# Hybrid layer with dilated attention, gated convolution, gated merge and layer norm

A Trainium2 kernel in Tile, and a series of changes to it. Each change is traced through the code, then its result is given.

The kernel modulates `x_prompt` and `x_sample` with rows computed from `c_prompt`, `c_sample` and `w_c`, splits the result into high and low parts `hH` and `hL`, and multiplies both by split columns of `w_in`, three matmuls per contraction tile. Attention, convolution and sample work run as generators that `tick` and `step_lane` advance between the matmul units. A last loop over eight token chunks merges the two branches into `yH` and `yL`, applies `w_o`, adds the residual and normalises. Code order under `tc.manual_schedule()` fixes what each engine issues, while tracked reads and writes supply the semaphores. Tagged tiles share slots: "wc" has four, "pab" four, and each of y0 to y3 has one.

## The inputs

The reference program's inputs, by name, type and shape:

~~~text
x_prompt: float32 [1, 2048, 1024]
x_sample: float32 [8, 1, 1024]
c_prompt: float32 [1, 1024]
c_sample: float32 [8, 1024]
cache_kv_w128: float32 [8, 128, 2, 4, 128]
cache_kv_w512: float32 [8, 512, 2, 4, 128]
cache_kv_w2048: float32 [8, 1024, 2, 4, 128]
state_conv: float32 [8, 30, 512]
w_c: float32 [1024, 3072]
b_c: float32 [3072]
w_in: float32 [1024, 8704]
b_in: float32 [8704]
conv_w: float32 [31, 512]
conv_b: float32 [512]
conv_norm_g: float32 [512]
conv_norm_b: float32 [512]
w_pa: float32 [512, 1024]
w_pb: float32 [512, 1024]
w_o: float32 [1024, 1024]
ln_g: float32 [1024]
ln_b: float32 [1024]
~~~

## The kernel

This version passes the check below. Parts that the changes do not touch are left out, as marked.

~~~python
import math
from contextlib import ExitStack
import concourse.bass as bass
import concourse.tile as tile
from concourse import mybir
from concourse._compat import with_exitstack
F32 = mybir.dt.float32
F32R = mybir.dt.float32r
AF = mybir.ActivationFunctionType
OP = mybir.AluOpType
AX = mybir.AxisListType
PSUM = bass.MemoryType.PSUM
DRAM = bass.MemoryType.DRAM
P = 128
D = 1024
L = 2048
NB = 8
T = L + NB
KT = D // P
GROUPS = ((128, 1), (512, 4), (2048, 16))
NKEY = (128, 128, 64)
ALPHA = 2.0 ** 0.25
EPS = 1e-5
QSC = 128.0 ** -0.5
BIG = 1e30
UNITS = ((0, 0, 512), (1, 0, 512), (2, 0, 512), (3, 0, 256), (3, 256, 264))
C_Q, C_K, C_V, C_GA, C_UA, C_UG, C_GB, C_MA, C_MB = 0, 12, 24, 36, 40, 44, 48, 52, 60
K_ID, K_TB, K_SB, K_OH, K_END = 0, 128, 384, 707, 771
def slope(g, j):
    return 2.0 ** (-8.0 * (4 * g + j + 1) / 12.0)
def f32(ap):
    return ap.bitcast(F32)
@with_exitstack
def hybrid_layer(ctx: ExitStack, tc: tile.TileContext, I, O):
    nc = tc.nc
    ctx.enter_context(tc.manual_schedule())
    PE, ACT, DVE, POOL = nc.tensor, nc.scalar, nc.vector, nc.gpsimd
    def ld(out, in_):
        nc.sync.dma_start(out, in_)
    clock = {"pe": 0.0, "dve": 0.0}
    def cost(ap, per=1.17, fix=60):
        n = 1
        for s in ap.shape[1:]:
            n *= s
        clock["dve"] += (fix + per * n) / 1000.0
    def vts(out, a, s1, s2, op0, op1=None):
        cost(out, 0.8)
        if op1 is None:
            DVE.tensor_scalar(out, a, s1, None, op0=op0)
        else:
            DVE.tensor_scalar(out, a, s1, s2, op0=op0, op1=op1)
    def vtt(out, a, b, op):
        cost(out)
        DVE.tensor_tensor(out, a, b, op=op)
    def vstt(out, a, s, b, op0, op1):
        cost(out)
        DVE.scalar_tensor_tensor(out, a, s, b, op0=op0, op1=op1)
    def vred(out, a, op, negate=False):
        cost(a)
        DVE.tensor_reduce(out, a, axis=AX.X, op=op, negate=negate)
    def vcopy(out, a):
        cost(out, 1.0)
        DVE.tensor_copy(out, a)
    post = []
    def later(fn):
        post.append(fn)
    def flush():
        fns, post[:] = post[:], []
        for fn in fns:
            fn()
    cst = ctx.enter_context(tc.tile_pool(name="cst", bufs=1))
    hp = ctx.enter_context(tc.tile_pool(name="hp", bufs=1))
    dp = ctx.enter_context(tc.tile_pool(name="dp", bufs=1, space=DRAM))
    wa = ctx.enter_context(tc.tile_pool(name="wa", bufs=2))
    psA_cm = tc.tile_pool(name="psA", bufs=1, space=PSUM)
    psA = psA_cm.__enter__()
    def ps(tag, shape=(P, 512)):
        bufs = {"pm": 3, "S": 2, "PT": 2, "U": 1}[tag]
        return psA.tile(list(shape), F32, name="ps_" + tag, tag=tag, bufs=bufs)
    kc = cst.tile([P, K_SB], F32, name="kc")
# ... lines 81 to 83 left out
    mhalf = cst.tile([P, 1], F32, name="mhalf")
    DVE.memset(mhalf, -0.5)
    orow = [dp.tile([L, 3, 130], F32, name=f"orow{j}") for j in range(4)]
    og_d = dp.tile([4, P, T], F32, name="og_d")
    cg_d = dp.tile([4, P, T], F32, name="cg_d")
    tm_d = dp.tile([8, P, T], F32, name="tm_d")
    tn_d = dp.tile([8, P, T], F32, name="tn_d")
    smp_d = dp.tile([3, 3, 32, P], F32, name="smp_d")
    gate_d = dp.tile([9, D], F32, name="gate_d")
    def h_tiles(x, n, c0=0):
        return [hp.tile([P, KT, 512 if c < 3 else 520], F32R, name=f"h{c}{x}", tag=f"h{c}{x}") for c in range(c0, c0 + n)]
    raws, wts = {}, {}
    def w_load(col):
        r = wa.tile([P, 1056], F32, name="raw", tag="raw")[:, :D].rearrange("p (k n) -> p k n", n=P)
        ld(r, I["w_in"][:, col * P:(col + 1) * P].rearrange("(k p) n -> p k n", p=P))
        raws[col] = r
    def w_split(col):
        r = raws.pop(col)
        wH = wa.tile([P, KT, P], F32R, name="wH", tag="wH")
        wL = wa.tile([P, 1056], F32R, name="wL", tag="wL")[:, :D].rearrange("p (k n) -> p k n", n=P)
        ACT.activation(wH, r, AF.Copy)
        POOL.tensor_tensor(wL, r, f32(wH), op=OP.subtract)
        wts[col] = (wH, wL)
    seq = [("ma", 0, 0)]
    for j in range(4):
        for g in range(3):
            seq += [("v", g, j), ("k", g, j), ("q", g, j)]
        if j:
            seq.append(("ga", j - 1, 0))
    seq += [("ma", 1, 0), ("ma", 2, 0)]
    n_attn = len(seq)
    for i in range(4):
        seq += [("ua", i, 0), ("ug", i, 0)]
        seq += [("ma", 3 + 2 * i, 0), ("ma", 4 + 2 * i, 0)] if i < 2 else [("ma", 7, 0), ("mb", 0, 0)] if i == 2 else []
    seq += [("mb", i, 0) for i in range(1, 8)]
    seq += [("ga", 3, 0), ("gb", 0, 0), ("gb", 1, 0)]
    n_mid = len(seq)
    seq += [("gb", 2, 0), ("gb", 3, 0)]
    def col_of(t):
        kind, a, b = t
        if kind in "qkv":
            return {"q": C_Q, "k": C_K, "v": C_V}[kind] + 4 * a + b
        return {"ga": C_GA, "ua": C_UA, "ug": C_UG, "gb": C_GB, "ma": C_MA, "mb": C_MB}[kind] + a
    st_cm = tc.tile_pool(name="st", bufs=1, side="right")
    st = st_cm.__enter__()
    ctok = st.tile([9, D], F32, name="ctok", tag="ctok")
    nc.scalar.dma_start(ctok[0:1, :], I["c_prompt"])
    nc.scalar.dma_start(ctok[1:9, :], I["c_sample"])
    order = [(b, h, k) for b in range(4) for h in range(2) for k in range(2)]
    wcs, xs = {}, {}
    def wc_load(b, h, k):
        wcs[b, h, k] = st.tile([P, 4, 256], F32, name="wc", tag="wc", bufs=4)
        ld(wcs[b, h, k], I["w_c"][k * 512:(k + 1) * 512, h * D + b * 256:h * D + (b + 1) * 256].rearrange("(k p) n -> p k n", p=P))
    def x_load(tt):
        xs[tt] = st.tile([P, D], F32, name="xs", tag="xs", bufs=8)
        ld(xs[tt], I["x_prompt"][0, tt * P:(tt + 1) * P, :])
    for hk in order[:4]:
        wc_load(*hk)
    for tt in range(4):
        x_load(tt)
    bnat = st.tile([92, P], F32, name="bnat")
    nc.scalar.dma_start(bnat[0:68, :], I["b_in"].rearrange("(n p) -> n p", p=P))
    nc.scalar.dma_start(bnat[68:92, :], I["b_c"].rearrange("(n p) -> n p", p=P))
    cwn = st.tile([34, 512], F32, name="cwn")
    nc.scalar.dma_start(cwn[0:31, :], I["conv_w"])
    for r, nm in enumerate(("conv_b", "conv_norm_g", "conv_norm_b")):
        nc.scalar.dma_start(cwn[31 + r:32 + r, :], I[nm].rearrange("(o n) -> o n", o=1))
    cT = cst.tile([P, KT, 9], F32, name="cT")
    cHL = st.tile([P, KT, 18], F32R, name="cHL")
    pc = ps("PT", (P, KT, 9))
    for kt in range(KT):
        PE.transpose(pc[:, kt, :], ctok[:, kt * P:(kt + 1) * P], ident[:9, :9])
    DVE.tensor_copy(cT, pc)
    ACT.activation(cHL[:, :, 0:9], cT, AF.Copy)
    DVE.tensor_tensor(cHL[:, :, 9:18], cT, f32(cHL[:, :, 0:9]), op=OP.subtract)
    bT = cst.tile([P, 92], F32, name="bT")
    pb = ps("U", (P, 92))
    PE.transpose(pb, bnat, ident[:92, :92])
    DVE.tensor_copy(bT, pb)
    hbT = cst.tile([P, 68], F32, name="hbT")
    DVE.tensor_scalar(hbT, bT[:, 0:68], 0.5, None, op0=OP.mult)
    qbT = cst.tile([P, 12], F32, name="qbT")
    DVE.tensor_scalar(qbT, bT[:, 0:12], QSC, None, op0=OP.mult)
    cwT = cst.tile([P, 4, 34], F32, name="cwT")
    pw = ps("U", (P, 4, 34))
    for i in range(4):
        PE.transpose(pw[:, i, :], cwn[:, i * P:(i + 1) * P], ident[:34, :34])
    DVE.tensor_copy(cwT, pw)
    cgb = cst.tile([P, 4, 2], F32, name="cgb")
    DVE.tensor_scalar(cgb, cwT[:, :, 32:34], 0.5, None, op0=OP.mult)
    cgb4 = cst.tile([P, 4, 2], F32, name="cgb4")
    DVE.tensor_scalar(cgb4, cwT[:, :, 32:34], 0.25, None, op0=OP.mult)
    wcH = [hp.tile([P, 4, 4, 256], F32R, name=f"wcH{x}", tag=f"h{3 - x}H") for x in range(2)]
    wcL = [hp.tile([P, 4, 4, 256], F32R, name=f"wcL{x}", tag=f"h{3 - x}L") for x in range(2)]
    modT = cst.tile([P, 2, KT, 9], F32, name="modT")
    mbias = cst.tile([P, 2, KT], F32, name="mbias")
    DVE.tensor_copy(mbias[:, 0, :], bT[:, 68:68 + KT])
    DVE.tensor_scalar(mbias[:, 1, :], bT[:, 68 + KT:68 + 2 * KT], 1.0, None, op0=OP.add)
    shT, s1T = modT[:, 0], modT[:, 1]
    def mod_split(b):
        for i in range(4 * b, 4 * b + 4):
            w = wcs.pop(order[i])
            H, Lo = wcH[b % 2][:, i % 4], wcL[b % 2][:, i % 4]
            ACT.activation(H, w, AF.Copy)
            (POOL if i % 3 == 2 else DVE).tensor_tensor(Lo, w, f32(H), op=OP.subtract)
            if i + 4 < len(order):
                wc_load(*order[i + 4])
    def mod_products(b, pmod):
        for x in range(4):
            o = pmod[:, (x // 2) * 256:(x // 2 + 1) * 256]
            for y in range(4):
                kt = 4 * (x % 2) + y
                PE.matmul(o, cHL[:, kt, :], wcH[b % 2][:, x, y, :], start=kt == 0, stop=False, skip_group_check=True)
                PE.matmul(o[0:9], cHL[:, kt, 0:9], wcL[b % 2][:, x, y, :], start=False, stop=kt == KT - 1,
                          skip_group_check=True)
    def mod_finish(b, pmod):
        mrow = st.tile([18, 512], F32, name="mrow", tag="ctok")
        DVE.tensor_copy(mrow, pmod)
        pt = ps("PT", (P, 2, 2, 18))
        for x in range(4):
            PE.transpose(pt[:, x // 2, x % 2, :], mrow[:, x * P:(x + 1) * P], ident[:18, :18])
        m = modT[:, :, 2 * b:2 * b + 2, :]
        DVE.tensor_tensor(m, pt[:, :, :, 0:9], mbias[:, :, 2 * b:2 * b + 2][:, :, :, None].to_broadcast([P, 2, 2, 9]), op=OP.add)
        DVE.tensor_tensor(m, m, pt[:, :, :, 9:18], op=OP.add)
    hH, hL = h_tiles("H", 2), h_tiles("L", 2)
    h_low = []
    def h_step(c, kt):
        px = ps(("S", "PT")[kt % 2])
        for i in range(4):
            PE.transpose(px[:, i * P:(i + 1) * P], xs[4 * c + i][:, kt * P:(kt + 1) * P], ident)
        H, Lo = hH[c][:, kt, 0:512], hL[c][:, kt, 0:512]
        tmp = st.tile([P, 512], F32, name="htmp", tag="htmp", bufs=4)
        DVE.tensor_scalar(tmp, px, s1T[:, kt, 0:1], shT[:, kt, 0:1], op0=OP.mult, op1=OP.add)
        ACT.activation(H, tmp, AF.Copy)
        if h_low:
            h_low.pop()()
        eng = DVE if (8 * c + kt) % 3 == 2 else POOL
        h_low.append(lambda: eng.tensor_tensor(Lo, tmp, f32(H), op=OP.subtract))
        if kt == KT - 1:
            for i in range(4):
                xs.pop(4 * c + i)
    def h_samples():
        xsm = st.tile([9, D], F32, name="xsm", tag="ctok")[:NB]
        ld(xsm, I["x_sample"].rearrange("b s d -> b (s d)"))
        px = ps("U", (P, KT, NB))
        for kt in range(KT):
            PE.transpose(px[:, kt, :], xsm[:, kt * P:(kt + 1) * P], ident[:NB, :NB])
        tmp = st.tile([P, KT, NB], F32, name="hs")
        DVE.tensor_tensor(tmp, px, s1T[:, :, 1:9], op=OP.mult)
        DVE.tensor_tensor(tmp, tmp, shT[:, :, 1:9], op=OP.add)
        ACT.activation(hH[3][:, :, 512:520], tmp, AF.Copy)
        DVE.tensor_tensor(hL[3][:, :, 512:520], tmp, f32(hH[3][:, :, 512:520]), op=OP.subtract)
    sqkv = {n: cst.tile([P, 3, 32], F32, name="s" + n) for n in "qkv"}
    sga = cst.tile([P, 4, NB], F32, name="sga")
    us = cst.tile([P, 4, NB], F32, name="us")
    oT = cst.tile([P, 4, NB], F32, name="oT")
    def products(p, col, c, n0, n, kt):
        wH, wL = wts[col]
        for x, (a, b) in enumerate(((wH, hH), (wH, hL), (wL, hH))):
            PE.matmul(p[:, :n], a[:, kt, :], b[c][:, kt, n0:n0 + n], start=kt == 0 and x == 0, stop=kt == KT - 1 and x == 2)
    pend = []
    def settle():
        fns, pend[:] = pend[:], []
        for fn in fns:
            fn()
    def unit(col, c, n0, n, ev, late=False):
        p = ps("pm")
        for kt in range(KT):
            products(p, col, c, n0, n, kt)
        clock["pe"] += 24 * n / 2400.0
        settle()
        if late:
            pend.append(lambda: ev(p, c, n0, n))
        else:
            ev(p, c, n0, n)
    def permuted(dst, g, c, n0, n):
        if g == 0:
            return dst[:, c * 512 + n0:c * 512 + n0 + n]
        if g == 1:
            v = dst.rearrange("p (r c i) -> p r c i", r=4, c=4)
            return v[:, :, c, n0 // 4:(n0 + n) // 4].rearrange("p r i -> p i r")
        v = dst.rearrange("p (r i) -> p r i", r=16)
        t0 = c * 512 + n0
        return v[:, :, t0 // 16:(t0 + n) // 16].rearrange("p r i -> p i r")
    def ev_qkv(kind, g, j, dst):
        idx = 4 * g + j
        col = {"q": C_Q, "k": C_K, "v": C_V}[kind] + idx
        bias = qbT[:, idx:idx + 1] if kind == "q" else bT[:, col:col + 1]
        sc = QSC if kind == "q" else 1.0
        def ev(p, c, n0, n):
            npr = min(n, 512 * (c + 1) - 512 * c - n0)
            src = p[:, :npr]
            if g:
                src = src.rearrange("p (i r) -> p i r", r=4 if g == 1 else 16)
            ACT.activation(permuted(dst, g, c, n0, npr), src, AF.Identity, bias=bias, scale=sc)
            if n > npr:
                ACT.activation(sqkv[kind].rearrange("p g (b j) -> p g b j", j=4)[:, g, :, j], p[:, npr:n], AF.Identity,
                               bias=bias, scale=sc)
        return ev
    def ev_merge(dst_d, d, col, pool, tag="ev", bufs=2):
        def ev(p, c, n0, n):
            e = pool.tile([P, 512], F32, name="ev", tag=tag, bufs=bufs)
            ACT.activation(e[:, :n], p[:, :n], AF.Tanh, bias=hbT[:, col:col + 1], scale=0.5)
            later(lambda: ld(dst_d[d, :, c * 512 + n0:c * 512 + n0 + n], e[:, :n]))
        return ev
    def ev_ga(j, pool, otp):
        col = C_GA + j
        def ev(p, c, n0, n):
            npr = min(n, 512 - n0)
            th = pool.tile([P, 512], F32, name="th", tag="th", bufs=1)
            ACT.activation(th[:, :n], p[:, :n], AF.Tanh, bias=hbT[:, col:col + 1], scale=0.5)
            e = pool.tile([P, 512], F32, name="ev", tag="ev", bufs=2)
            ACT.activation(e[:, :n], p[:, :n], AF.Identity, bias=bT[:, col:col + 1])
            if n > npr:
                vstt(sga[:, j, :], th[:, npr:n], 1.0, e[:, npr:n], OP.add, OP.mult)
            po = otp(c, n0, npr)
            vtt(e[:, :npr], e[:, :npr], po, OP.mult)
            vstt(e[:, :npr], th[:, :npr], 1.0, e[:, :npr], OP.add, OP.mult)
            later(lambda: ld(og_d[j, :, c * 512 + n0:c * 512 + n0 + npr], e[:, :npr]))
        return ev
    def batches(g):
        if g == 0:
            return [[(n, n > 0) for n in range(2 * b, 2 * b + 2)] for b in range(8)]
        if g == 1:
            out = [[(4 * r, False) for r in range(4)]]
            for c in range(1, 4):
                for r in (0, 2):
                    out.append([(4 * r + c, True), (4 * (r + 1) + c, True)])
            return out
        return [[(r, False) for r in range(4 * b, 4 * b + 4)] for b in range(4)]
    def orow_ap(g, j, blks):
        b0, nb = blks[0][0], len(blks)
        if g == 0:
            return orow[j][:].rearrange("(n q) g x -> q n g x", q=P)[:, b0:b0 + nb, g, :]
        if g == 1:
            v = orow[j][:].rearrange("(c q r) g x -> c q r g x", c=4, r=4)
            r0, c0 = b0 // 4, b0 % 4
            return v[c0, :, r0:r0 + nb, g, :]
        return orow[j][:].rearrange("(q r) g x -> q r g x", r=16)[:, b0:b0 + nb, g, :]
    def attention(g, j, hi, Q, K, V):
# ... lines 324 to 326 left out
        def segs(blks):
            o, s = [], 0
            for b, prev in blks:
                o.append((b, prev, s))
                s += 2 if prev else 1
            return o
        def s_qk(i):
            S = ps("S", (P, 4, P))
# ... lines 335 to 339 left out
            X = ra.tile([P, 4, P], F32, name="X", tag="X", bufs=2)
            mz = ra.tile([P, 4, 2], F32, name="mz", tag="mz", bufs=4)
# ... lines 342 to 357 left out
        def s_tr(i):
            X, mz = stt[i]
            ns = sum(2 if p else 1 for _, p in bts[i])
            pt = ps("PT", (P, 4, P))
            for s in range(ns):
                PE.transpose(pt[:, s, :], X[:, s, :], ident)
            clock["pe"] += 0.11 * ns
            Y = ra.tile([P, 4, P], F32, name="Y", tag="Y", bufs=2)
            ACT.activation(Y[:, :ns, :], pt[:, :ns, :], AF.Copy)
            stt[i][0] = Y
        def s_pv(i):
            Y, mz = stt.pop(i)
            nb = len(bts[i])
            U = ps("U", (P, 4, P))
# ... lines 372 to 377 left out
            Uo = ra.tile([P, 4, 130], F32, name="Uo", tag="Uo", bufs=2)
# ... lines 379 to 392 left out
    def kv_out(which, g, j, r0, nr):
        if g == 0:
            return O["kv_w128_prompt"][0, :, which, j, :][:, None, :]
        if g == 1:
            return O["kv_w512_prompt"][0, :, which, j, :].rearrange("(i r) d -> i r d", r=4)[:, r0:r0 + nr, :]
        return O["kv_w2048_prompt"][0, :, which, j, :].rearrange("(i r) d -> i r d", r=16)[:, r0:r0 + nr, :]
    def k_rows(g, j, K):
        grp = {0: [[15]], 1: [[3, 7, 11, 15]], 2: [list(range(4 * i, 4 * i + 4)) for i in range(4)]}[g]
        for i, bl in enumerate(grp):
            pt = ps("PT", (P, 4, P))
            for s, b in enumerate(bl):
                PE.transpose(pt[:, s, :], K[:, b * P:(b + 1) * P], ident)
            Y = ra.tile([P, 4, P], F32, name="Y", tag="Y", bufs=2)
            nb = len(bl)
            vcopy(Y[:, :nb, :], pt[:, :nb, :])
            later(lambda Y=Y, i=i, nb=nb: ld(kv_out(0, g, j, 4 * i if g == 2 else 0, nb), Y[:, :nb, :]))
            yield
    def v_rows(g, j, vT, V):
        for i in range(4):
            pt = ps("PT", (P, 4, P))
            for s in range(4):
                PE.transpose(pt[:, s, :], vT[:, (4 * i + s) * P:(4 * i + s + 1) * P], ident)
            vcopy(V[:, 4 * i:4 * i + 4, :], pt)
            if i % 2:
                if i == 3:
                    bl = {0: slice(15, 16), 1: slice(3, 16, 4), 2: slice(0, 16)}[g]
                    later(lambda: ld(kv_out(1, g, j, 0, {0: 1, 1: 4, 2: 16}[g]), V[:, bl, :]))
                yield
    def combiner(j, bufs, pool):
        ov = orow[j][:].rearrange("(n q) g x -> q n (g x)", q=P)
        part = {}
        def load(c):
            o = bufs[c % 2].rearrange("p (n g x) -> p n g x", n=4, g=3)
            ld(o.rearrange("p n g x -> p n (g x)"), ov[:, 4 * c:4 * c + 4, :])
            part[c] = o
        def work(c):
            o = part[c]
            sm = pool.tile([P, 32], F32, name="cs", tag="cs", bufs=2)
            M, R = sm[:, 0:4], sm[:, 4:8]
            F = sm[:, 8:20].rearrange("p (n g) -> p n g", g=3)
            Z = sm[:, 20:32].rearrange("p (n g) -> p n g", g=3)
# ... lines 434 to 446 left out
        def out(c, n0, npr):
            po = ps("S")
            for i in range(npr // P):
                PE.transpose(po[:, i * P:(i + 1) * P], part[c][:, n0 // P + i, 0, 0:P], ident)
            clock["pe"] += 0.44
            return po[:, :npr]
# ... lines 453 to 455 left out
    def mark(gen, *names):
        yield from gen
        done.update(names)
    def step_lane():
        while lane:
            try:
                next(lane[0])
                return True
            except StopIteration:
                lane.pop(0)
        return False
    def guard(name):
        while name not in done:
            flush()
            assert step_lane() or name in done, name
    conv_lane = []
    def ga_tile(i, j, bufs, pool, ticks):
# ... lines 473 to 476 left out
        for k, (c, n0, n) in enumerate(UNITS):
            unit(C_GA + j, c, n0, n, ev, late=True)
            if n0 == 0:
                work(c)
# ... lines 481 to 487 left out
    def conv_step():
        while conv_lane:
            try:
                next(conv_lane[0])
                return True
            except StopIteration:
                conv_lane.pop(0)
        if ("conv", 3) in done and "tail" not in done:
            done.add("tail")
            lane.append(mark(conv_samples(), "csamp"))
            lane.append(conv_norm())
        return False
    def tick():
        flush()
        step_lane()
        clock["dve"] = max(clock["dve"], clock["pe"] - 8)
        while clock["dve"] < clock["pe"]:
            if not conv_step():
                break
    def prefetch(i, k):
        if k == 1 and i + 1 < len(seq):
            w_split(col_of(seq[i + 1]))
            if i + 2 < len(seq):
                w_load(col_of(seq[i + 2]))
    col = col_of(seq[0])
    ev = ev_merge(tm_d, 0, col, st, "htmp", 4)
    steps = [(c, kt) for c in range(4) for kt in range(KT)]
    pcur = []
    def first_products(s):
        c, kt = steps[s]
        parts = [(n0, n) for cc, n0, n in UNITS if cc == c]
        if kt == 0:
            pcur[:] = [ps("pm") for _ in parts]
        for p, (n0, n) in zip(pcur, parts):
            products(p, col, c, n0, n, kt)
        if kt == KT - 1:
            flush()
            for p, (n0, n) in zip(pcur, parts):
                ev(p, c, n0, n)
            prefetch(0, c)
    at = 0
    mod_split(0)
    w_load(col)
    for b in range(4):
        pmod = ps("S", (18, 512))
        mod_products(b, pmod)
        if b < 3:
            mod_split(b + 1)
        mod_finish(b, pmod)
        if b == 0:
            w_split(col)
        h_step(0, 2 * b)
        h_step(0, 2 * b + 1)
        while at < 2 * b:
            first_products(at)
            at += 1
    w_load(col_of(seq[1]))
    for tt in range(4, 12):
        x_load(tt)
    hH += h_tiles("H", 2, 2)
    hL += h_tiles("L", 2, 2)
    for s in range(KT, len(steps)):
        h_step(*steps[s])
        if s == 2 * KT:
            h_samples()
            for tt in range(12, 16):
                x_load(tt)
        first_products(at)
        at += 1
    h_low.pop()()
    while at < len(steps):
        first_products(at)
        at += 1
    flush()
    st_cm.__exit__(None, None, None)
    ra_cm = tc.tile_pool(name="ra", bufs=2, side="right")
    ra = ra_cm.__enter__()
    hd = {n: ra.tile([P, L], F32, name="hd_" + n, tag="hd_" + n, bufs=1) for n in ("k0", "k1", "q", "v")}
    Vn = ra.tile([P, 16, P], F32, name="hd_V", tag="hd_V", bufs=1)
    for i in range(1, n_attn):
        kind, a, b = seq[i]
        col = col_of(seq[i])
        g, j = a, b
        hi = 3 * j + g
# ... lines 572 to 601 left out
        if kind == "q":
            lane.append(attention(g, j, hi, hd["q"], hd[f"k{hi % 2}"], Vn))
            lane.append(mark(k_rows(g, j, hd[f"k{hi % 2}"]), ("krows", hi)))
    while step_lane():
        flush()
    flush()
    ra_cm.__exit__(None, None, None)
    r4 = ctx.enter_context(tc.tile_pool(name="r4", bufs=1, side="right"))
    rb_cm = tc.tile_pool(name="rb", bufs=1, side="right")
    rb = rb_cm.__enter__()
    stg = rb.tile([P, 2 * D], F32, name="stg")
    ys = {}
    def ytile(i, dt=F32):
        return r4.tile([P, 2112], dt, name=f"y{i}", tag=f"y{i}")
    def evt(tag="ev", bufs=2):
        return r4.tile([P, 528], F32, name=tag, tag=tag, bufs=bufs)
    def rows_bcast(ap, n):
        return ap.rearrange("(o n) -> o n", o=1).to_broadcast([n, ap.shape[0]])
    def s_attn():
        y2, y3 = ytile(2), ytile(3)
        nat = [y2[:32, 384 * n:384 * (n + 1)].rearrange("p (g d) -> p g d", g=3) for n in range(3)]
        SC = y2[:, 1152:1248].rearrange("p (g r) -> p g r", g=3)
        PT = y2[:, 1248:1344].rearrange("p (g r) -> p g r", g=3)
        Sr = y2[:32, 1344:1667]
        SB = y2[:32, 1667:1990]
        ms = y2[:32, 1990:1998]
        OH = y2[:, 2000:2064].rearrange("p (b m) -> p b m", b=NB)
# ... lines 629 to 643 left out
        def rows(g, w, b0, nb):
            v = caches[g][b0:b0 + nb, 0:NKEY[g] * GROUPS[g][1]:GROUPS[g][1], w, :, :]
            return v.rearrange("b r j d -> r b (j d)")
        def k_load(i):
            g, bp = work[i]
            h = i % 2
            kk = y3[:NKEY[g], h * D:(h + 1) * D]
            ld(kk.rearrange("p (b x) -> p b x", b=2), rows(g, 0, 2 * bp, 2))
            qq = stg[:NKEY[g], h * D:(h + 1) * D]
            ld(qq, rows_bcast(smp_d[0, g, 8 * bp:8 * bp + 8, :].rearrange("r d -> (r d)"), NKEY[g]))
            return kk, qq
# ... lines 655 to 663 left out
        def v_load(b):
            t = (y3, stg)[b % 2][:, 0:1536].rearrange("p (g x) -> p g x", g=3)
            for g in range(3):
                ld(t[:NKEY[g], g:g + 1, :], rows(g, 1, b, 1))
            return t
# ... lines 669 to 693 left out
        for b in range(NB):
            t = vt.pop(0)
            for g in range(3):
# ... lines 697 to 701 left out
                else:
                    POOL.tensor_tensor(v, v, pg, op=OP.mult)
            POOL.tensor_tensor(t[:, 0, :], t[:, 0, :], t[:, 1, :], op=OP.add)
            POOL.tensor_tensor(t[:64, 0, :], t[:64, 0, :], t[:64, 2, :], op=OP.add)
            yield
            PE.matmul(po, OH[:, b, :], t[:, 0, :], start=b == 0, stop=b == NB - 1)
# ... lines 708 to 722 left out
        def g_load(kt):
            t = stg[:, (kt % 2) * D:(kt % 2 + 1) * D]
            ld(t, I["w_c"][kt * P:(kt + 1) * P, 2 * D:3 * D])
            return t
        nxt = [g_load(0), g_load(1)]
        yield
        for kt in range(KT):
            w = nxt.pop(0)
            for n in range(2):
                PE.matmul(pg[n], cT[:, kt, :], w[:, n * 512:(n + 1) * 512], start=kt == 0, stop=kt == KT - 1)
            clock["pe"] += 1.72
            if kt + 2 < KT:
                nxt.append(g_load(kt + 2))
            yield
        for n in range(2):
            vtt(gr[:, n * 512:(n + 1) * 512], pg[n], bcg[:, n * 512:(n + 1) * 512], OP.add)
        vts(gr, gr, 0.5, None, OP.mult)
        later(lambda: ld(gate_d[:], gr))
        yield
    def u_rows(i, u):
        pt = ps("PT", (30, 256))
        PE.transpose(pt[:, 0:P], u[:, L:L + 30], ident)
        PE.transpose(pt[:NB, P:2 * P], us[:, i, :], ident)
        e = stg[:30, 256 * i:256 * (i + 1)]
        vcopy(e[:, 0:P], pt[:, 0:P])
        vcopy(e[:NB, P:2 * P], pt[:NB, P:2 * P])
        later(lambda: ld(O["conv_prompt"][0, :, i * P:(i + 1) * P], e[:, 0:P]))
        later(lambda: ld(O["conv_sample"][:, 29, i * P:(i + 1) * P], e[:NB, P:2 * P]))
        yield
    def conv(i, u):
        if i >= 2:
            guard("samples")
        y = ys[i] = ytile(i)
        cw = cwT[:, i, :]
        M = 1536
        vts(y[:, :M], u[:, 0:M], cw[:, 0:1], cw[:, 31:32], OP.mult, OP.add)
        ACT.activation(y[:, M:L], u[:, M:L], AF.Identity, bias=cw[:, 31:32], scale=cw[:, 0:1])
        yield
        for t in range(1, 31):
            vstt(y[:, :M], u[:, t:t + M], cw[:, t:t + 1], y[:, :M], OP.mult, OP.add)
            tmp = evt("th", 1)
            for h in range(2):
                o = slice(M + 256 * h, M + 256 * (h + 1))
                th = tmp[:, 256 * h:256 * (h + 1)]
                ACT.activation(th, u[:, o.start + t:o.stop + t], AF.Copy, scale=cw[:, t:t + 1])
                POOL.tensor_tensor(y[:, o], y[:, o], th, op=OP.add)
            yield
        done.add(("conv", i))
    def conv_samples():
        ld(O["conv_sample"][:, 0:29, :], I["state_conv"][:, 1:30, :])
        sv = stg[:120, D:2 * D].rearrange("p (h n) -> p h n", h=2)
        ld(sv, I["state_conv"].rearrange("(h b) t n -> (b t) h n", h=2))
        yield
        for i in range(4):
            pt = ps("PT", (P, 240))
            for h in range(2):
                PE.transpose(pt[:, 120 * h:120 * (h + 1)], sv[:, h, i * P:(i + 1) * P], ident[:120, :120])
            pv = pt.rearrange("p (b t) -> p b t", t=30)
            tmp = stg[:, 240 * (i % 2):240 * (i % 2 + 1)].rearrange("p (b t) -> p b t", t=30)
            vtt(tmp, pv, cwT[:, i, 0:30][:, None, :].to_broadcast([P, NB, 30]), OP.mult)
            yo = ys[i][:, L:T]
            vred(yo, tmp, OP.add)
            vstt(yo, us[:, i, :], cwT[:, i, 30:31], yo, OP.mult, OP.add)
            vts(yo, yo, cwT[:, i, 31:32], None, OP.add)
            yield
    def rstd_of(sm, m):
        POOL.tensor_scalar(sm[:m, 2:3], sm[:m, 1:2], EPS, None, op0=OP.add)
        POOL.tensor_tensor(sm[:m, 2:3], sm[:m, 2:3], mhalf[:m], op=OP.pow)
        vstt(sm[:m, 3:4], sm[:m, 0:1], -1.0, sm[:m, 2:3], OP.mult, OP.mult)
    def conv_norm():
        nrm = rb.tile([P, 2080], F32, name="nrm", tag="u", bufs=2)[:, :2048].rearrange("p (t n) -> p t n", t=4)
        for c in range(5):
            tt = [(c * 512 + P * k, P) for k in range(4)] if c < 4 else [(L, NB)]
            nt, n = (4, 512) if c < 4 else (1, NB)
            for k, (t0, m) in enumerate(tt):
# ... lines 798 to 800 left out
                sm = r4.tile([P, 4], F32, name="lnm", tag="lnm", bufs=4)
                st6 = r4.tile([P, 6], F32, name="ln6", tag="ln6", bufs=2)
# ... lines 803 to 805 left out
                rstd_of(sm, m)
                ACT.activation(nrm[:m, k, :], px[:m], AF.Identity, bias=sm[:m, 3:4], scale=sm[:m, 2:3])
                clock["pe"] += 0.44
                if k % 2:
# ... lines 810 to 812 left out
            for i in range(4):
                pt = ps("PT")
                for k, (t0, m) in enumerate(tt):
                    PE.transpose(pt[:, k * P:k * P + m], nrm[:m, k, i * P:(i + 1) * P], ident[:m, :m])
                clock["pe"] += 0.44
                th = evt("th", 1)
                ACT.activation(th[:, :n], pt[:, :n], AF.Tanh, bias=cgb[:, i, 1:2], scale=cgb[:, i, 0:1])
                yv = ys[i][:, c * 512:c * 512 + n]
                vts(yv, pt[:, :n], cgb4[:, i, 0:1], cgb4[:, i, 1:2], OP.mult, OP.add)
                vstt(yv, th[:, :n], 1.0, yv, OP.add, OP.mult)
                if i % 2:
                    yield
            done.add(("ln", c))
    def ev_glu(kind, i, col, u):
        def ev(p, c, n0, n):
            npr = min(n, 512 - n0)
            uv = u[:, 30 + c * 512 + n0:30 + c * 512 + n0 + npr]
            if kind == "ua":
                ACT.activation(uv, p[:, :npr], AF.Identity, bias=hbT[:, col:col + 1], scale=0.5)
                if n > npr:
                    ACT.activation(us[:, i, :], p[:, npr:n], AF.Identity, bias=hbT[:, col:col + 1], scale=0.5)
                return
            th = evt()
            ACT.activation(th[:, :n], p[:, :n], AF.Tanh, bias=hbT[:, col:col + 1], scale=0.5)
            vstt(uv, th[:, :npr], 1.0, uv, OP.add, OP.mult)
            if n > npr:
                vstt(us[:, i, :], th[:, npr:n], 1.0, us[:, i, :], OP.add, OP.mult)
        return ev
    def ev_gb(i, col):
        def ev(p, c, n0, n):
            th = evt("th", 1)
            t0 = c * 512 + n0
            ACT.activation(th[:, :n], p[:, :n], AF.Tanh, bias=hbT[:, col:col + 1], scale=0.5)
            e = evt()
            vstt(e[:, :n], p[:, :n], bT[:, col:col + 1], ys[i][:, t0:t0 + n], OP.add, OP.mult)
            vstt(e[:, :n], th[:, :n], 1.0, e[:, :n], OP.add, OP.mult)
            later(lambda: ld(cg_d[i, :, t0:t0 + n], e[:, :n]))
        return ev
    lane.append(mark(s_attn(), "samples"))
    utile = {}
    for i in range(n_attn, n_mid):
        kind, a, _ = seq[i]
        col = col_of(seq[i])
        if kind == "ua":
# ... lines 857 to 860 left out
            u = utile[a] = rb.tile([P, 2080], F32, name="u", tag="u", bufs=2)
# ... lines 862 to 867 left out
        elif kind == "ga":
# ... lines 869 to 871 left out
            ub = rb.tile([P, 2080], F32, name="cmb", tag="u", bufs=2)
# ... lines 873 to 898 left out
    rc = ctx.enter_context(tc.tile_pool(name="rc", bufs=1, side="right"))
    oH, oL, bH, bL = (rc.tile([P, 4, 264], F32R, name=n) for n in ("oH", "oL", "bH", "bL"))
    gs = rc.tile([NB, D], F32, name="gs")
    wC = {}
    pieces = []
    for nm, k0, tag in (("w_pa", 0, 0), ("w_pb", 0, 1), ("w_o", 0, 2), ("w_o", 4, 3)):
        for k in range(4):
            pieces.append((nm, k0 + k, tag, k))
    wst = [ytile(0), ytile(1)]
    praw = [wa.tile([P, 1056], F32, name="raw", tag="raw")[:, :D] for _ in range(2)]
    praw += [wst[(x // 2) % 2][:, (x % 2) * D:(x % 2 + 1) * D] for x in range(14)]
    def p_load(x):
        nm, kt, tag, k = pieces[x]
        ld(praw[x], I[nm][kt * P:(kt + 1) * P, :])
    def p_split(x):
        nm, kt, tag, k = pieces[x]
        if k == 0:
            wC[tag] = (hp.tile([P, 4, D], F32R, name=f"wc{tag}H", tag=f"h{tag}H"),
                       hp.tile([P, 4, D], F32R, name=f"wc{tag}L", tag=f"h{tag}L"))
        H, Lo = (t[:, k, :] for t in wC[tag])
        ACT.activation(H, praw[x], AF.Copy)
        (DVE if k % 2 else POOL).tensor_tensor(Lo, praw[x], f32(H), op=OP.subtract)
        if x >= 2 and x + 4 < len(pieces):
            p_load(x + 4)
    ocr = {}
    def oc_load(cc, z):
        t0, n = 256 * cc, 256 if cc < 7 else 264
        r = ocr[z] = rc.tile([P, 4, 264], F32, name="ocr", tag="ocr")
        ld(r[:, :, :n], (og_d, cg_d)[z][:].rearrange("j p t -> p j t")[:, :, t0:t0 + n])
    def oc_split(cc, z):
        n = 256 if cc < 7 else 264
        (H, Lo), r = ((oH, oL), (bH, bL))[z], ocr.pop(z)
        ACT.activation(H[:, :, :n], r[:, :, :n], AF.Copy)
        (DVE, POOL)[z].tensor_tensor(Lo[:, :, :n], r[:, :, :n], f32(H[:, :, :n]), op=OP.subtract)
    def m_load(cc, h):
        t0, n = 256 * cc, 256 if cc < 7 else 264
        out = []
        for src in (tm_d, tn_d):
            t = wa.tile([P, 1056], F32, name="mrg", tag=("raw", "wL")[h]).rearrange("p (d n) -> p d n", d=4)
            ld(t[:, :, :n], src[4 * h:4 * h + 4, :, t0:t0 + n].rearrange("d p t -> p d t"))
            out.append(t)
        return out
    w_split(col_of(seq[n_mid + 1]))
    evs = [ev_gb(a, C_GB + a) for a in (2, 3)]
    for x in range(6):
# ... lines 944 to 952 left out
            if x == "m_load":
                mg = m_load(0, 0)
            elif isinstance(x, int):
                p_split(x)
            else:
                (oc_load if "load" in x else oc_split)(0, int(x[-2]))
    flush()
    psA_cm.__exit__(None, None, None)
    psC = ctx.enter_context(tc.tile_pool(name="psC", bufs=4, space=PSUM))
    yH, yL = ytile(2, F32R), ytile(3, F32R)
    yH, yL = (t.rearrange("p (d n) -> p d n", d=8) for t in (yH, yL))
    yc2, yc3 = ytile(0), ytile(1)
    gate, lng, lnb = yc2[:, 0:D], yc2[:, D:2 * D], yc3[:, 0:D]
    xbuf = [wa.tile([P, D], F32, name="xr", tag="wH") for _ in range(2)] + [yc3[:, D:2 * D]]
    toks = [(t * P, P) for t in range(16)] + [(L, NB)]
    xt = {}
    def xr_load(t):
        t0, m = toks[t]
        b = xbuf[t % 3][:m]
        ld(b, I["x_prompt"][0, t0:t0 + m, :] if m == P else I["x_sample"].rearrange("b s d -> b (s d)"))
        xt[t] = b
    def epilogue(t, py):
        t0, m = toks[t]
        x = xt.pop(t)
        gt = gate if m == P else gs
        st = r4.tile([P, 2, 6], F32, name="st", tag="st", bufs=2)
        sm = r4.tile([P, 4], F32, name="lnm", tag="lnm", bufs=4)
        for h in range(2):
            hs = slice(h * 512, (h + 1) * 512)
            tmp = evt("th", 1)
            vtt(tmp[:m, :512], py[h][:m], gt[:m, hs], OP.mult)
            vstt(x[:, hs], x[:, hs], ALPHA, tmp[:m, :512], OP.mult, OP.add)
            DVE.bn_stats(st[:m, h, :], x[:, hs])
        DVE.bn_aggr(sm[:m, 0:2], st[:m])
        rstd_of(sm, m)
        ACT.activation(x, x, AF.Identity, bias=sm[:m, 3:4], scale=sm[:m, 2:3])
        for h in range(2) if t >= 15 else (None,):
            hs = slice(0, D) if h is None else slice(h * 512, (h + 1) * 512)
            eng = DVE if h == 0 else POOL
            eng.tensor_tensor(x[:, hs], x[:, hs], lng[:m, hs], op=OP.mult)
            eng.tensor_tensor(x[:, hs], x[:, hs], lnb[:m, hs], op=OP.add)
        dst = O["y_prompt"][0, t0:t0 + m, :] if m == P else O["y_sample"].rearrange("b s d -> b (s d)")
        def store():
            ld(dst, x)
            if t + 3 < len(toks):
                xr_load(t + 3)
        later(store)
    for cc in range(8):
        n = 256 if cc < 7 else 264
        mgn = []
        for d in range(8):
            pp = [psC.tile([P, 512], F32, name="pab", tag="pab") for _ in range(2)]
            for p, (H, Lo), wt in ((pp[0], (oH, oL), wC[0]), (pp[1], (bH, bL), wC[1])):
                i = 0
                for kt in range(4):
                    wH, wL = (w[:, kt, d * P:(d + 1) * P] for w in wt)
                    for a, b in ((wH, H), (wH, Lo), (wL, H)):
                        PE.matmul(p[:, :n], a, b[:, kt, :n], start=i == 0, stop=i == 11)
                        i += 1
            e1, e2 = evt(), pp[1]
            tm, tn = mg[2 * (d // 4)][:, d % 4, :n], mg[2 * (d // 4) + 1][:, d % 4, :n]
            vstt(e1[:, :n], tm, 1.0, pp[0][:, :n], OP.add, OP.mult)
            vstt(e2[:, :n], tn, 1.0, pp[1][:, :n], OP.add, OP.mult)
            vtt(e1[:, :n], e1[:, :n], e2[:, :n], OP.add)
            ACT.activation(yH[:, d, :n], e1[:, :n], AF.Copy)
            vtt(yL[:, d, :n], e1[:, :n], f32(yH[:, d, :n]), OP.subtract)
            if cc == 0 and d < 3:
                p_split(13 + d)
                if d == 0:
# ... lines 1022 to 1037 left out
        for t in [2 * cc, 2 * cc + 1] if cc < 7 else [16, 14, 15]:
            c0 = toks[t][0] - 256 * cc
            m = toks[t][1]
            py = [psC.tile([P, 512], F32, name="py", tag="py") for _ in range(2)]
# ... lines 1042 to 1049 left out
_INS = ["x_prompt", "x_sample", "c_prompt", "c_sample", "cache_kv_w128", "cache_kv_w512", "cache_kv_w2048", "state_conv",
        "w_c", "b_c", "w_in", "b_in", "conv_w", "conv_b", "conv_norm_g", "conv_norm_b", "w_pa", "w_pb", "w_o", "ln_g",
        "ln_b"]
_OUTS = [("y_prompt", (1, L, D)), ("y_sample", (NB, 1, D)), ("kv_w128_prompt", (1, 128, 2, 4, 128)),
# ... lines 1054 to 1071 left out
def kernel(**inputs):
# ... lines 1073 to 1078 left out
    I = {n: nc.dram_tensor(n, a.shape, mybir.dt.from_np(a.dtype), kind="ExternalInput").ap() for n, a in arrays.items()}
    O = {n: nc.dram_tensor(n, s, F32, kind="ExternalOutput").ap() for n, s in _OUTS}
# ... lines 1081 to 1085 left out
~~~

## The check

Each version is built for the chip and then run in the instruction-level simulator with its race detector on. The run must end, and the outputs must be finite and agree with the reference within bounds. A version can fail by a data race (a PSUM bank conflict among them), a semaphore race, a deadlock, NaN or inf, wrong values, a read of memory that it has not written, or a refusal by the build. The simulator fills memory that was never written with NaN and refuses most reads of bytes that still belong to an earlier tile. Tile gives a tile its slot at its first write; tiles of one tag take their slots in the order in which the code first writes them, while other ready work may be reordered; a deadlock over slots is found when the kernel is built.

## Change 1, to the kernel above

~~~diff
--- before.py
+++ after.py
@@ -141,6 +141,8 @@
         wc_load(*hk)
     for tt in range(4):
         x_load(tt)
+    for hk in order[2:4]:
+        wc_load(*hk)
     bnat = st.tile([92, P], F32, name="bnat")
     nc.scalar.dma_start(bnat[0:68, :], I["b_in"].rearrange("(n p) -> n p", p=P))
     nc.scalar.dma_start(bnat[68:92, :], I["b_c"].rearrange("(n p) -> n p", p=P))
@@ -173,29 +175,27 @@
     DVE.tensor_scalar(cgb, cwT[:, :, 32:34], 0.5, None, op0=OP.mult)
     cgb4 = cst.tile([P, 4, 2], F32, name="cgb4")
     DVE.tensor_scalar(cgb4, cwT[:, :, 32:34], 0.25, None, op0=OP.mult)
-    wcH = [hp.tile([P, 4, 4, 256], F32R, name=f"wcH{x}", tag=f"h{3 - x}H") for x in range(2)]
-    wcL = [hp.tile([P, 4, 4, 256], F32R, name=f"wcL{x}", tag=f"h{3 - x}L") for x in range(2)]
+    wcH = hp.tile([P, 4, 4, 256], F32R, name="wcH", tag="h3H")
+    wcL = hp.tile([P, 4, 4, 256], F32R, name="wcL", tag="h3L")
     modT = cst.tile([P, 2, KT, 9], F32, name="modT")
     mbias = cst.tile([P, 2, KT], F32, name="mbias")
     DVE.tensor_copy(mbias[:, 0, :], bT[:, 68:68 + KT])
     DVE.tensor_scalar(mbias[:, 1, :], bT[:, 68 + KT:68 + 2 * KT], 1.0, None, op0=OP.add)
     shT, s1T = modT[:, 0], modT[:, 1]
-    def mod_split(b):
-        for i in range(4 * b, 4 * b + 4):
-            w = wcs.pop(order[i])
-            H, Lo = wcH[b % 2][:, i % 4], wcL[b % 2][:, i % 4]
+    def mod_products(b, h, pmod):
+        for k in range(2):
+            i = 4 * b + 2 * h + k
+            w = wcs.pop((b, h, k))
+            H, Lo = wcH[:, i % 4], wcL[:, i % 4]
             ACT.activation(H, w, AF.Copy)
             (POOL if i % 3 == 2 else DVE).tensor_tensor(Lo, w, f32(H), op=OP.subtract)
             if i + 4 < len(order):
                 wc_load(*order[i + 4])
-    def mod_products(b, pmod):
-        for x in range(4):
-            o = pmod[:, (x // 2) * 256:(x // 2 + 1) * 256]
-            for y in range(4):
-                kt = 4 * (x % 2) + y
-                PE.matmul(o, cHL[:, kt, :], wcH[b % 2][:, x, y, :], start=kt == 0, stop=False, skip_group_check=True)
-                PE.matmul(o[0:9], cHL[:, kt, 0:9], wcL[b % 2][:, x, y, :], start=False, stop=kt == KT - 1,
-                          skip_group_check=True)
+            o = pmod[:, h * 256:(h + 1) * 256]
+            for x in range(4):
+                kt = 4 * k + x
+                PE.matmul(o, cHL[:, kt, :], H[:, x, :], start=kt == 0, stop=False, skip_group_check=True)
+                PE.matmul(o[0:9], cHL[:, kt, 0:9], Lo[:, x, :], start=False, stop=kt == KT - 1, skip_group_check=True)
     def mod_finish(b, pmod):
         mrow = st.tile([18, 512], F32, name="mrow", tag="ctok")
         DVE.tensor_copy(mrow, pmod)
@@ -205,7 +205,7 @@
         m = modT[:, :, 2 * b:2 * b + 2, :]
         DVE.tensor_tensor(m, pt[:, :, :, 0:9], mbias[:, :, 2 * b:2 * b + 2][:, :, :, None].to_broadcast([P, 2, 2, 9]), op=OP.add)
         DVE.tensor_tensor(m, m, pt[:, :, :, 9:18], op=OP.add)
-    hH, hL = h_tiles("H", 2), h_tiles("L", 2)
+    hH, hL = h_tiles("H", 3), h_tiles("L", 3)
     h_low = []
     def h_step(c, kt):
         px = ps(("S", "PT")[kt % 2])
@@ -250,6 +250,8 @@
         p = ps("pm")
         for kt in range(KT):
             products(p, col, c, n0, n, kt)
+            if kt == 3 and n > 300 and "csamp" in done:
+                step_lane()
         clock["pe"] += 24 * n / 2400.0
         settle()
         if late:
@@ -525,27 +527,27 @@
             for p, (n0, n) in zip(pcur, parts):
                 ev(p, c, n0, n)
             prefetch(0, c)
+    w_load(col)
     at = 0
-    mod_split(0)
-    w_load(col)
     for b in range(4):
         pmod = ps("S", (18, 512))
-        mod_products(b, pmod)
-        if b < 3:
-            mod_split(b + 1)
+        mod_products(b, 0, pmod)
+        while at < 2 * b - 1:
+            first_products(at)
+            at += 1
+        mod_products(b, 1, pmod)
         mod_finish(b, pmod)
         if b == 0:
             w_split(col)
+            w_load(col_of(seq[1]))
+            for tt in range(4, 8):
+                x_load(tt)
         h_step(0, 2 * b)
         h_step(0, 2 * b + 1)
-        while at < 2 * b:
-            first_products(at)
-            at += 1
-    w_load(col_of(seq[1]))
-    for tt in range(4, 12):
+    for tt in range(8, 12):
         x_load(tt)
-    hH += h_tiles("H", 2, 2)
-    hL += h_tiles("L", 2, 2)
+    hH += h_tiles("H", 1, 3)
+    hL += h_tiles("L", 1, 3)
     for s in range(KT, len(steps)):
         h_step(*steps[s])
         if s == 2 * KT:
@@ -754,18 +756,10 @@
             guard("samples")
         y = ys[i] = ytile(i)
         cw = cwT[:, i, :]
-        M = 1536
-        vts(y[:, :M], u[:, 0:M], cw[:, 0:1], cw[:, 31:32], OP.mult, OP.add)
-        ACT.activation(y[:, M:L], u[:, M:L], AF.Identity, bias=cw[:, 31:32], scale=cw[:, 0:1])
+        vts(y[:, :L], u[:, 0:L], cw[:, 0:1], cw[:, 31:32], OP.mult, OP.add)
         yield
         for t in range(1, 31):
-            vstt(y[:, :M], u[:, t:t + M], cw[:, t:t + 1], y[:, :M], OP.mult, OP.add)
-            tmp = evt("th", 1)
-            for h in range(2):
-                o = slice(M + 256 * h, M + 256 * (h + 1))
-                th = tmp[:, 256 * h:256 * (h + 1)]
-                ACT.activation(th, u[:, o.start + t:o.stop + t], AF.Copy, scale=cw[:, t:t + 1])
-                POOL.tensor_tensor(y[:, o], y[:, o], th, op=OP.add)
+            vstt(y[:, :L], u[:, t:t + L], cw[:, t:t + 1], y[:, :L], OP.mult, OP.add)
             yield
         done.add(("conv", i))
     def conv_samples():
~~~

The change feeds each w_c piece's split straight into its products through a single wcH/wcL pair, repeats the loads of order[2:4], interleaves first_products and lane steps, and runs conv wholly on the vector engine. Two things are to be checked: whether the repeated wc_load calls get "wc" slots without waiting on later-queued work, and whether every first_products call reads only hL parts already written.

The loads of `order[:4]` fill the four slots of tag "wc". The added `for hk in order[2:4]:` rebinds two entries of `wcs` before anything pops them, so the first tiles of `order[2]` and `order[3]` have one accessor each, their own load. A slot is released after all accessors of its tile, so two slots come free when those earlier loads land, and the repeats need two. Each later `wc_load(*order[i + 4])` is written after the copy and the subtract that read piece i. No load waits on work queued behind it.

`h_step` issues the previous part's subtract with `h_low.pop()()` and stores its own. At the inner loop of b = 1, 2, 3 the parts stepped are 0-1, 0-3 and 0-5, so the low parts issued are 0, 0-2 and 0-4. The bound `2 * b - 1` lets `first_products` reach 0, 2 and 4. In the loop from `KT`, step s issues low part s - 1 and `first_products` runs s - 3. The closing `h_low.pop()()` precedes steps 29 to 31. Every read follows its write. The `wcH` and `wcL` pair is rewritten by tracked writes that wait for the matmuls before them, the lane step inside `unit` cannot take the bank of `p`, whose slot stays held until `ev` has read it, and `u[:, t:t + L]` covers the columns that the kernel above reads in pieces.

Verdict: it passes the check.

Result: the version passed the check.

## Change 2, on top of change 1

~~~diff
--- before.py
+++ after.py
@@ -137,7 +137,7 @@
     def x_load(tt):
         xs[tt] = st.tile([P, D], F32, name="xs", tag="xs", bufs=8)
         ld(xs[tt], I["x_prompt"][0, tt * P:(tt + 1) * P, :])
-    for hk in order[:4]:
+    for hk in order[:2]:
         wc_load(*hk)
     for tt in range(4):
         x_load(tt)
@@ -953,9 +953,9 @@
     flush()
     psA_cm.__exit__(None, None, None)
     psC = ctx.enter_context(tc.tile_pool(name="psC", bufs=4, space=PSUM))
-    yH, yL = ytile(2, F32R), ytile(3, F32R)
+    yH, yL = ytile(0, F32R), ytile(1, F32R)
     yH, yL = (t.rearrange("p (d n) -> p d n", d=8) for t in (yH, yL))
-    yc2, yc3 = ytile(0), ytile(1)
+    yc2, yc3 = ytile(2), ytile(3)
     gate, lng, lnb = yc2[:, 0:D], yc2[:, D:2 * D], yc3[:, 0:D]
     xbuf = [wa.tile([P, D], F32, name="xr", tag="wH") for _ in range(2)] + [yc3[:, D:2 * D]]
     toks = [(t * P, P) for t in range(16)] + [(L, NB)]
~~~

The change issues the first loads of order[2:4] once, after the x_prompt loads, and swaps the tags of yH, yL with those of yc2, yc3. Two things are to be checked: whether every p_split read of wst precedes the first writes of yH and yL in the slots of y0 and y1, and whether each wcs entry is loaded before mod_products pops it.

`praw[14]` and `praw[15]` come from x = 12 and 13 of `for x in range(14)`, and `(x // 2) % 2` is 0 for both, so they are the halves of `wst[0]`, the tile of tag y0. Their reads are `p_split(13 + d)` at cc = 0, d = 1 and d = 2. `yH` now also has tag y0, in a pool with `bufs=1`, and is first written at d = 0 by `ACT.activation(yH[:, d, :n], e1[:, :n], AF.Copy)`.

That write waits for the slot of `wst[0]`. The slot waits for `ACT.activation(H, praw[x], AF.Copy)` of pieces 14 and 15, which stand behind the write on ACT, a strict FIFO by the Trainium skill (PSUM — Partial Sum Buffer). DVE stops at `vtt(yL[:, d, :n]`, which reads `yH`. The pairs of d = 1 and d = 2 then hold all four "pab" slots, and d = 3 gets none.

`yL` conflicts likewise with piece 13 in `wst[1]`, but its write needs `yH` first. For `wcs`, `order[:2]` and `order[2:4]` are each loaded once before b = 0 pops them, and the load of piece i + 4 is written right after the split of piece i. The circle at y0 never opens.

Verdict: it deadlocks.

Result: the version deadlocked.

~~~text
DeadlockException: Deadlock detected!
Tile y0_14208 (needed by I-14244, InstActivation from kernel.py::1011) is waiting for a slot of tag 'y0' (without tag= or offset=, a tile's tag is its name) of pool 'r4' (bufs=1); all of that tag's slots are held by y0_13824.
Tile pab_14327 (needed by I-14329, InstMatmult from kernel.py::1004) is waiting for a slot of tag 'pab' (without tag= or offset=, a tile's tag is its name) of pool 'psC' (bufs=4); all of that tag's slots are held by pab_14259, pab_14260, pab_14293, pab_14294.
Tile mrg_14391 (needed by I-14392, InstDMACopy from kernel.py::39) is waiting for a slot of tag 'raw' of pool 'wa' (bufs=2); all of that tag's slots are held by mrg_14056, mrg_14058.
If the tiles on a line above must be live at the same time, raise bufs= for their tag or give some of them another tag.
[cut]
~~~

## Change 3, on top of change 1

~~~diff
--- before.py
+++ after.py
@@ -137,7 +137,7 @@
     def x_load(tt):
         xs[tt] = st.tile([P, D], F32, name="xs", tag="xs", bufs=8)
         ld(xs[tt], I["x_prompt"][0, tt * P:(tt + 1) * P, :])
-    for hk in order[:4]:
+    for hk in order[:2]:
         wc_load(*hk)
     for tt in range(4):
         x_load(tt)
@@ -532,7 +532,7 @@
     for b in range(4):
         pmod = ps("S", (18, 512))
         mod_products(b, 0, pmod)
-        while at < 2 * b - 1:
+        while at < 2 * b:
             first_products(at)
             at += 1
         mod_products(b, 1, pmod)
~~~

The change loads order[2:4] only once, after the x_prompt loads, and lets first_products run through step 2 * b - 1 between the two mod_products calls. Two things are to be checked: whether each hL[0] part is written by its h_low closure before first_products reads it, and whether the "wc" slots free up in the order in which wc_load fills them.

`h_step` appends its subtract to `h_low`, and the next `h_step` issues it through `h_low.pop()()` (for the last step, the closing `h_low.pop()()` does). The loop between the two `mod_products` calls stands before that b's own `h_step` calls. When b = 1 reaches it, only `h_step(0, 0)` and `h_step(0, 1)` have run, so low part 0 is issued and part 1 is still a closure. With `while at < 2 * b:` the loop takes `at` = 0 and `at` = 1. The second trip gives `products` kt = 1, and its pair `(wH, hL)` has the matmul read `hL[0][:, 1, 0:512]`. The subtract that fills this range is issued in `h_step(0, 2)`, after the loop, so it is ordered behind the read.

For "wc", `order[:2]` and then `order[2:4]` occupy four slots with four tiles, all before the first pop. `mod_products` reads piece i with the ACT copy and the DVE or POOL subtract, and only then calls `wc_load(*order[i + 4])`, so each new piece follows the readers of one old piece. The slots hold, but step 1 multiplies by bytes of `hL[0]` that nothing has written.

Verdict: it reads memory that it has not written, or goes out of bounds.

Result: the version read memory that it had not written, or went out of bounds.

~~~text
RuntimeError: Attempt to read data for sbuf tensor h0L_157 (id: 34) accessed memory that's uninitialized
~~~
